# Input layer norm rebuilt as a deeper pipeline: four input slots, four PSUM transpose tiles, and reordered loads and engine steps

A Trainium2 kernel in raw Bass, reviewed for correctness before it was run.

## The reference

~~~python
import jax, jax.numpy as jnp
from jax import lax
import numpy as np
D_MODEL = 1024
BATCH = 1
SEQ = 2048
DEPTH = 1
DEC_BATCH = 1
DEC_SEQ = 32
PAST_LEN = 2048
CHUNK = 64
CONV_DIM = D_MODEL // 2
CONV_W = 3
N_HEADS = 8
HEAD_DIM = 64
ATT_DIM = N_HEADS * HEAD_DIM
QBLOCK = 128
FORGET_BIAS = 2.0
LN_EPS = 1e-5
ALPHA = (2.0 * DEPTH) ** 0.25
BETA = (8.0 * DEPTH) ** -0.25
IN_COLS = 4 * CONV_DIM + 3 * ATT_DIM + N_HEADS + ATT_DIM + 2 * D_MODEL
kernel_name = "hybrid_shortconv_fox_stream_step"
def _split_points():
    sizes = [CONV_DIM] * 4 + [ATT_DIM] * 3 + [N_HEADS, ATT_DIM]
    pts, acc = [], 0
    for s in sizes:
        acc += s
        pts.append(acc)
    return pts
def _layer_norm(x, g, b):
    xf = x.astype(jnp.float32)
    mu = jnp.mean(xf, axis=-1, keepdims=True)
    var = jnp.mean(jnp.square(xf - mu), axis=-1, keepdims=True)
    y = (xf - mu) * lax.rsqrt(var + LN_EPS) * g.astype(jnp.float32) + b.astype(jnp.float32)
    return y.astype(x.dtype)
def _fox_attention(q, k, v, cq, ck, q_offset):
    b, tq, h, dh = q.shape
    tk = k.shape[1]
    qb = min(QBLOCK, tq)
    nb = tq // qb
    scale = dh ** -0.5
    q_blocks = q.reshape(b, nb, qb, h, dh).swapaxes(0, 1)
    cq_blocks = cq.reshape(b, nb, qb, h).swapaxes(0, 1)
    q_pos = (q_offset + jnp.arange(tq, dtype=jnp.int32)).reshape(nb, qb)
    k_pos = jnp.arange(tk, dtype=jnp.int32)
    ck_t = ck.swapaxes(1, 2)
    def one_block(args):
        qblk, cblk, pblk = args
        logits = jnp.einsum('bqhd,bkhd->bhqk', qblk, k, preferred_element_type=jnp.float32) * scale
        logits = logits + cblk.swapaxes(1, 2)[..., None] - ck_t[:, :, None, :]
        mask = k_pos[None, :] <= pblk[:, None]
        logits = jnp.where(mask, logits, -jnp.inf)
        probs = jax.nn.softmax(logits, axis=-1)
        return jnp.einsum('bhqk,bkhd->bqhd', probs.astype(v.dtype), v)
    out = lax.map(one_block, (q_blocks, cq_blocks, q_pos))
    return out.swapaxes(0, 1).reshape(b, tq, h, dh)
def _trunk_layer(x, w_in, b_f, conv_w, w_proj_a, w_proj_b, w_out, ln_g, ln_b,
                 conv_prev, past_k, past_v, past_logf):
    bsz, t, _ = x.shape
    proj = x @ w_in
    x_a, gate_b, gate_c, z_a, q, k, v, f_logit, z_b, merge = jnp.split(proj, _split_points(), axis=-1)
    u = gate_c * x_a
    if conv_prev is None:
        conv_prev = jnp.zeros((bsz, CONV_W - 1, CONV_DIM), u.dtype)
    full = jnp.concatenate([conv_prev.astype(u.dtype), u], axis=1)
    conv = sum(full[:, i:i + t] * conv_w[i] for i in range(CONV_W))
    y_a = gate_b * conv * jax.nn.silu(z_a)
    new_conv = full[:, -(CONV_W - 1):]
    q = q.reshape(bsz, t, N_HEADS, HEAD_DIM)
    k = k.reshape(bsz, t, N_HEADS, HEAD_DIM)
    v = v.reshape(bsz, t, N_HEADS, HEAD_DIM)
    logf = jax.nn.log_sigmoid(f_logit.astype(jnp.float32) + b_f.astype(jnp.float32))
    if past_k is None:
        c_new = jnp.cumsum(logf, axis=1)
        keys, vals, ck, offset = k, v, c_new, 0
    else:
        c_past = jnp.cumsum(past_logf.astype(jnp.float32), axis=1)
        c_new = c_past[:, -1:] + jnp.cumsum(logf, axis=1)
        keys = jnp.concatenate([past_k.astype(k.dtype), k], axis=1)
        vals = jnp.concatenate([past_v.astype(v.dtype), v], axis=1)
        ck = jnp.concatenate([c_past, c_new], axis=1)
        offset = past_k.shape[1]
    att = _fox_attention(q, keys, vals, c_new, ck, offset).reshape(bsz, t, ATT_DIM)
    y_b = att * jax.nn.silu(z_b)
    g = jax.nn.sigmoid(merge)
    g_a, g_b = g[..., :D_MODEL], g[..., D_MODEL:]
    mixed = g_a * (y_a @ w_proj_a) + g_b * (y_b @ w_proj_b)
    sub = mixed @ w_out
    y = _layer_norm(ALPHA * x + sub, ln_g, ln_b)
    return y, k, v, logf.astype(x.dtype), new_conv
def _run_trunk(x, ln_in_g, ln_in_b, w_in, b_f, conv_w, w_proj_a, w_proj_b, w_out, ln_g, ln_b,
               cache_k=None, cache_v=None, cache_logf=None, state_conv=None):
    h = _layer_norm(x, ln_in_g, ln_in_b)
    ks, vs, lfs, cs = [], [], [], []
    for l in range(DEPTH):
        has_past = cache_k is not None
        h, k, v, lf, cv = _trunk_layer(
            h, w_in[l], b_f[l], conv_w[l], w_proj_a[l], w_proj_b[l], w_out[l], ln_g[l], ln_b[l],
            state_conv[l] if has_past else None,
            cache_k[l] if has_past else None,
            cache_v[l] if has_past else None,
            cache_logf[l] if has_past else None)
        ks.append(k); vs.append(v); lfs.append(lf); cs.append(cv)
    return h, jnp.stack(ks), jnp.stack(vs), jnp.stack(lfs), jnp.stack(cs)
def setup_inputs(seed: int = 0) -> dict:
    key = jax.random.key(seed)
    ks = jax.random.split(key, 18)
    n = jax.random.normal
    f32 = jnp.float32
    return {
        "x_prompt": n(ks[0], (BATCH, SEQ, D_MODEL), f32),
        "x_sample": n(ks[1], (DEC_BATCH, DEC_SEQ, D_MODEL), f32),
        "cache_k": n(ks[2], (DEPTH, DEC_BATCH, PAST_LEN, N_HEADS, HEAD_DIM), f32),
        "cache_v": n(ks[3], (DEPTH, DEC_BATCH, PAST_LEN, N_HEADS, HEAD_DIM), f32),
        "cache_logf": jax.nn.log_sigmoid(FORGET_BIAS + n(ks[4], (DEPTH, DEC_BATCH, PAST_LEN, N_HEADS), f32)),
        "state_conv": n(ks[5], (DEPTH, DEC_BATCH, CONV_W - 1, CONV_DIM), f32),
        "ln_in_g": 1.0 + 0.02 * n(ks[6], (D_MODEL,), f32),
        "ln_in_b": 0.02 * n(ks[7], (D_MODEL,), f32),
        "w_in": n(ks[8], (DEPTH, D_MODEL, IN_COLS), f32) * D_MODEL ** -0.5,
        "b_f": FORGET_BIAS + 0.1 * n(ks[9], (DEPTH, N_HEADS), f32),
        "conv_w": n(ks[10], (DEPTH, CONV_W, CONV_DIM), f32) * CONV_W ** -0.5,
        "w_proj_a": n(ks[11], (DEPTH, CONV_DIM, D_MODEL), f32) * (CONV_DIM ** -0.5 * BETA),
        "w_proj_b": n(ks[12], (DEPTH, ATT_DIM, D_MODEL), f32) * (ATT_DIM ** -0.5 * BETA),
        "w_out": n(ks[13], (DEPTH, D_MODEL, D_MODEL), f32) * (D_MODEL ** -0.5 * BETA),
        "ln_g": 1.0 + 0.02 * n(ks[14], (DEPTH, D_MODEL), f32),
        "ln_b": 0.02 * n(ks[15], (DEPTH, D_MODEL), f32),
    }
def reference(x_prompt, x_sample, cache_k, cache_v, cache_logf, state_conv,
              ln_in_g, ln_in_b, w_in, b_f, conv_w, w_proj_a, w_proj_b, w_out, ln_g, ln_b):
    y_prompt, k_prompt, v_prompt, logf_prompt, conv_prompt = _run_trunk(
        x_prompt, ln_in_g, ln_in_b, w_in, b_f, conv_w, w_proj_a, w_proj_b, w_out, ln_g, ln_b)
    y_sample, k_sample, v_sample, logf_sample, conv_sample = _run_trunk(
        x_sample, ln_in_g, ln_in_b, w_in, b_f, conv_w, w_proj_a, w_proj_b, w_out, ln_g, ln_b,
        cache_k, cache_v, cache_logf, state_conv)
    return (y_prompt, y_sample, k_prompt, v_prompt, logf_prompt, conv_prompt,
            k_sample, v_sample, logf_sample, conv_sample)
_drawn_inputs = setup_inputs
def setup_inputs(seed=0):
    import zlib
    import numpy as np
    out = dict(_drawn_inputs(seed))
    spreads = {}
    factors = {'cache_k': 6.839,
     'cache_v': 5.028,
     'cache_logf': 8.0,
     'state_conv': 4.178,
     'ln_g': 2.875,
     'ln_b': 2.865}
    for name, (base, spread) in spreads.items():
        noise = np.random.default_rng([zlib.crc32(name.encode()), seed]).standard_normal(out[name].shape)
        drawn = base * np.exp(spread * noise) if base else spread * noise
        out[name] = __import__('jax').numpy.asarray(drawn.astype(out[name].dtype))
    for name, factor in factors.items():
        out[name] = (out[name] * factor).astype(out[name].dtype)
    return out
~~~

## The kernel before

This version passed the check below.

Parts that the change does not touch are left out, as marked.

~~~python
from contextlib import ExitStack
import concourse.bass as bass
from concourse import mybir
F32 = mybir.dt.float32
F32R = mybir.dt.float32r
BF16 = mybir.dt.bfloat16
ALU = mybir.AluOpType
ACT = mybir.ActivationFunctionType
AX_X = mybir.AxisListType.X
P = 128
D = 1024
KT = D // P
SEQ = 2048
DEC = 32
PAST = 2048
T = SEQ + DEC
CH = 416
NCH = T // CH
SUB = CH // 4
TAIL = SEQ - (NCH - 1) * CH
H = 8
HD = 64
ATT = H * HD
CONV = 512
CW = 3
NB = SEQ // P
QW = 512
NQ = SEQ // QW
EPS = 1e-5
ALPHA = 2.0 ** 0.25
SCALE = HD ** -0.5
MASKED = -1e30
CKW = SEQ + PAST + DEC
N_TILES = 48
def build(nc, x_prompt, x_sample, cache_k, cache_v, cache_logf, state_conv, ln_in, w_tiles, w_f, b_f,
# ... lines 36 to 38 left out
    with ExitStack() as root:
        def dram(name, shape):
            return nc.dram_tensor(name, shape, F32, kind="Internal").ap()
        s = dict(
            h=dram("h_rows", (T, D)), qh=dram("q_hi", (ATT, T)), ql=dram("q_lo", (ATT, T)),
            kh=dram("k_hi", (ATT, T)), kl=dram("k_lo", (ATT, T)),
            vh=dram("v_hi", (T, ATT)), vl=dram("v_lo", (T, ATT)),
            zb=dram("silu_zb", (ATT, T)), g=dram("merge_gates", (2 * D, T)),
            yah=dram("ya_hi", (CONV, T)), yal=dram("ya_lo", (CONV, T)),
            ybh=dram("yb_hi", (ATT, T)), ybl=dram("yb_lo", (ATT, T)),
            ck=dram("forget_rows", (2, H, CKW)), sums=dram("sums", (H, SEQ)), rcps=dram("rcps", (H, SEQ)), mixed=dram("mixed", (D, T)),
        )
        with ExitStack() as ctx:
            hT_hi = ctx.enter_context(nc.sbuf_tensor("hT_hi", [P, KT, T], F32R))
            hT_lo = ctx.enter_context(nc.sbuf_tensor("hT_lo", [P, KT, T], F32R))
            input_norm(nc, root, s, hT_hi, hT_lo, x_prompt, x_sample, ln_in, ident)
            forget_gates(nc, root, s, hT_hi, hT_lo, w_f, b_f, cache_logf, ident, logf_prompt, logf_sample)
            projections(nc, root, s, hT_hi, hT_lo, w_tiles, conv_w, state_conv, ident,
                        k_prompt, v_prompt, k_sample, v_sample, conv_prompt, conv_sample)
        prompt_attention(nc, root, s, ident, causal)
        sample_attention(nc, root, s, cache_k, cache_v, ident, causal, blocks)
        merge(nc, root, s, wpa_tiles, wpb_tiles)
        output_norm(nc, root, s, w_out, ln_out, y_prompt, y_sample)
def tools(nc, ctx, root, tag):
    def sb(name, shape, dt=F32):
        return ctx.enter_context(nc.sbuf_tensor(f"{tag}_{name}", shape, dt))
    def pb(name, shape=(P, 512), dt=F32):
        return ctx.enter_context(nc.psum_tensor(f"{tag}_{name}", list(shape), dt))
    def sem(name):
        held.append(nc.alloc_semaphore(name=f"{tag}_{name}"))
        return held[-1]
    def clear():
        nc.clear_and_free_semaphores(held)
        nc.all_engine_barrier()
    held = []
    ctx.callback(clear)
    return sb, pb, sem
def settled(sp, passed):
    def wait(q, n):
        sp.wait_ge(q, n)
        if not isinstance(n, int):
            sp.sem_inc(passed, 1)
    return wait
def input_norm(nc, root, s, hT_hi, hT_lo, x_prompt, x_sample, ln_in, ident):
    with ExitStack() as ctx:
        sb, pb, sem = tools(nc, ctx, root, "ln0")
        x = sb("x", [P, 2, D])
        xn = sb("xn", [P, 2, D])
        h = sb("h", [P, 2, D])
        gain = sb("gain", [P, D])
        shift = sb("shift", [P, D])
        eye = sb("eye", [P, P])
        stats = sb("stats", [P, 2, 12])
        mv = sb("mv", [P, 2, 2])
        rstd = sb("rstd", [P, 2])
        nmr = sb("nmr", [P, 2])
        var = sb("var", [P, 2])
        power = sb("power", [P, 1])
        tp = [pb(f"tp{i}", (P, KT, P)) for i in range(2)]
        const_in = sem("const_in")
        x_in = [sem(f"x_in{i}") for i in range(2)]
        aux, aggr_done, passed, sp_passed = sem("aux"), sem("aggr"), sem("passed"), sem("sp_passed")
        stats_done, mv_done, rstd_done, coef_done = sem("stats"), sem("mv"), sem("rstd"), sem("coef")
        xn_done, gained, h_done, turned, hi_done, lo_done = (
            sem("xn"), sem("gained"), sem("h"), sem("turned"), sem("hi"), sem("lo"))
        h_out = [sem(f"h_out{i}") for i in range(2)]
        N = NB + 1
        block = ctx.enter_context(nc.Block())
        @block.sync
        def _(sp):
            wait = settled(sp, sp_passed)
            sp.dma_start(gain[:, :], ln_in[0:1, :].broadcast_to([P, D])).then_inc(const_in, 16)
            sp.dma_start(shift[:, :], ln_in[1:2, :].broadcast_to([P, D])).then_inc(const_in, 16)
            sp.dma_start(eye[:, :], ident).then_inc(const_in, 16)
            def load(t, b, rows):
                src = x_sample if rows == DEC else x_prompt[bass.ds(t * P, P), :]
                sp.dma_start(x[0:rows, b, :], src).then_inc(x_in[b], 16)
            def store(t, b, rows):
                wait(h_done, t + 1)
                sp.dma_start(s["h"][bass.ds(t * P, rows), :], h[0:rows, b, :]).then_inc(h_out[b], 16)
            load(0, 0, P)
            load(1, 1, P)
            with sp.Fori(0, 7) as i:
                for b in range(2):
                    store(2 * i + b, b, P)
                    wait(xn_done, 2 * i + b + 1)
                    load(2 * i + b + 2, b, P)
            store(14, 0, P)
            sp.wait_ge(xn_done, 15)
            load(16, 0, DEC)
            store(15, 1, P)
            store(16, 0, DEC)
            sp.wait_ge(h_out[0], 16 * 9)
            sp.wait_ge(h_out[1], 16 * 8)
        @block.vector
        def _(dve):
            def front(t, b, rows):
                r = slice(0, rows)
                dve.wait_ge(x_in[b], t * 8 + 16 - 8 * b)
                dve.bn_stats(stats[r, b, 0:6], x[r, b, 0:512])
                dve.bn_stats(stats[r, b, 6:12], x[r, b, 512:1024]).then_inc(stats_done, 1)
                dve.wait_ge(stats_done, t + 1)
                dve.sem_inc(passed, 1)
                dve.bn_aggr(mv[r, b, :], stats[r, b, :]).then_inc(aggr_done, 1)
                dve.wait_ge(aggr_done, t + 1)
                dve.tensor_scalar(var[r, b:b + 1], mv[r, b, 1:2], EPS, None, ALU.add).then_inc(mv_done, 1)
                dve.wait_ge(rstd_done, t + 1)
                dve.tensor_scalar(nmr[r, b:b + 1], mv[r, b, 0:1], rstd[r, b:b + 1], -1.0, ALU.mult, ALU.mult)\
                   .then_inc(coef_done, 1)
                dve.wait_ge(xn_done, t + 1)
                dve.tensor_tensor(xn[r, b, :], xn[r, b, :], gain[r, :], ALU.mult).then_inc(gained, 1)
            def low(t, b, rows):
                dve.wait_ge(hi_done, t + 1)
                tok = bass.ds(t * P, rows)
                dve.tensor_tensor(hT_lo[:, :, tok], tp[b][:, :, 0:rows], hT_hi[:, :, tok].bitcast(F32),
                                  ALU.subtract).then_inc(lo_done, 1)
            dve.wait_ge(const_in, 48)
            front(0, 0, P)
            with dve.Fori(0, 7) as i:
                front(2 * i + 1, 1, P)
                low(2 * i, 0, P)
                front(2 * i + 2, 0, P)
                low(2 * i + 1, 1, P)
            front(15, 1, P)
            low(14, 0, P)
            front(16, 0, DEC)
            low(15, 1, P)
            low(16, 0, DEC)
        @block.scalar
        def _(act):
            def norm(t, b, rows, first=False):
                r = slice(0, rows)
                act.wait_ge(coef_done, t + 1)
                if not first:
                    act.wait_ge(h_done, t - 1)
                act.activation(xn[r, b, :], x[r, b, :], ACT.Identity, bias=nmr[r, b:b + 1],
                               scale=rstd[r, b:b + 1]).then_inc(xn_done, 1)
            def high(t, b, rows):
                act.wait_ge(turned, t + 1)
                act.activation(hT_hi[:, :, bass.ds(t * P, rows)], tp[b][:, :, 0:rows], ACT.Copy)\
                   .then_inc(hi_done, 1)
            norm(0, 0, P, True)
            norm(1, 1, P, True)
            high(0, 0, P)
            with act.Fori(0, 7) as i:
                norm(2 * i + 2, 0, P)
                high(2 * i + 1, 1, P)
                norm(2 * i + 3, 1, P)
                high(2 * i + 2, 0, P)
            norm(16, 0, DEC)
            high(15, 1, P)
            high(16, 0, DEC)
        @block.gpsimd
        def _(pool):
            def add_shift(t, b, rows, first=False):
                r = slice(0, rows)
                pool.wait_ge(gained, t + 1)
                if not first:
                    pool.wait_ge(turned, t - 1)
                    pool.wait_ge(h_out[b], t * 8 - 8 * b)
                pool.tensor_tensor(h[r, b, :], xn[r, b, :], shift[r, :], ALU.add).then_inc(h_done, 1)
            def inverse_std(t, b, rows):
                r = slice(0, rows)
                pool.wait_ge(mv_done, t + 1)
                pool.tensor_tensor(rstd[r, b:b + 1], var[r, b:b + 1], power[r, :], ALU.pow).then_inc(rstd_done, 1)
            pool.memset(power[:, :], -0.5).then_inc(aux, 1)
            pool.wait_ge(aux, 1)
            pool.wait_ge(const_in, 48)
            inverse_std(0, 0, P)
            inverse_std(1, 1, P)
            add_shift(0, 0, P, True)
            inverse_std(2, 0, P)
            add_shift(1, 1, P, True)
            with pool.Fori(0, 6) as i:
                inverse_std(2 * i + 3, 1, P)
                add_shift(2 * i + 2, 0, P)
                inverse_std(2 * i + 4, 0, P)
                add_shift(2 * i + 3, 1, P)
            inverse_std(15, 1, P)
            add_shift(14, 0, P)
            inverse_std(16, 0, DEC)
            add_shift(15, 1, P)
            add_shift(16, 0, DEC)
        @block.tensor
        def _(pe):
            def turn(t, b, rows, first=False):
                pe.wait_ge(h_done, t + 1)
                if not first:
                    pe.wait_ge(lo_done, t - 1)
                for k in range(KT):
                    last = pe.transpose(tp[b][:, k, 0:rows], h[0:rows, b, k * P:(k + 1) * P], eye[0:rows, 0:rows])
                last.then_inc(turned, 1)
            pe.wait_ge(const_in, 48)
            turn(0, 0, P, True)
            turn(1, 1, P, True)
            with pe.Fori(0, 7) as i:
                turn(2 * i + 2, 0, P)
                turn(2 * i + 3, 1, P)
            turn(16, 0, DEC)
def forget_gates(nc, root, s, hT_hi, hT_lo, w_f, b_f, cache_logf, ident, logf_prompt, logf_sample):
    with ExitStack() as ctx:
        sb, pb, sem = tools(nc, ctx, root, "fg")
        wf = sb("wf", [P, KT, H])
        wf_hi = sb("wf_hi", [P, KT, P], F32R)
        wf_lo = sb("wf_lo", [P, KT, P], F32R)
        bias = sb("bias", [H, 1])
        eye = sb("eye", [P, P])
        past_rows = sb("past_rows", [P, NB, H])
        z = sb("z", [H, T])
        cum = sb("cum", [H, T])
        logf = sb("logf", [H, T])
        past = sb("past", [H, PAST])
        ones = sb("ones", [H, PAST])
        cum_past = sb("cum_past", [H, PAST])
        hi = sb("hi", [H, T], F32R)
        lo = sb("lo", [H, T], F32R)
        logf_rows = sb("logf_rows", [SUB, T // SUB, H])
        proj = [pb(f"proj{i}") for i in range(NCH)]
        tp = pb("tp")
        tq = [pb(f"tq{i}") for i in range(2)]
        loaded, zeroed, w_hi, w_lo, proj_done = sem("loaded"), sem("zeroed"), sem("w_hi"), sem("w_lo"), sem("proj")
        z_done, soft, logf_done, summed = sem("z"), sem("soft"), sem("logf"), sem("summed")
        past_turned, past_copied, rows_turned, rows_copied = (
            sem("past_turned"), sem("past_copied"), sem("rows_turned"), sem("rows_copied"))
        hi_done, lo_done, out, out_ck = sem("hi"), sem("lo"), sem("out"), sem("out_ck")
        ck = s["ck"]
        parts = [(cum_past, PAST, [(0, PAST, SEQ)]), (cum, T, [(0, SEQ, 0), (SEQ, T, SEQ + PAST)])]
        full = SEQ // SUB
        rest = SEQ - full * SUB
        block = ctx.enter_context(nc.Block())
        @block.sync
        def _(sp):
            sp.dma_start(wf[:, :, :], w_f).then_inc(loaded, 16)
            sp.dma_start(bias[:, :], b_f).then_inc(loaded, 16)
            sp.dma_start(eye[:, :], ident).then_inc(loaded, 16)
            sp.dma_start(past_rows[:, :, :], cache_logf.rearrange("(b p) h -> p b h", p=P)).then_inc(loaded, 16)
            n = 0
            for i, (_, _, cols) in enumerate(parts):
                sp.wait_ge(lo_done, i + 1)
                for a, b, at in cols:
                    sp.dma_start(ck[0, :, at:at + b - a], hi[:, a:b].bitcast(F32)).then_inc(out_ck, 16)
                    sp.dma_start(ck[1, :, at:at + b - a], lo[:, a:b].bitcast(F32)).then_inc(out_ck, 16)
                    n += 32
# ... lines 282 to 294 left out
        def _(dve):
# ... lines 296 to 308 left out
            dve.scalar_tensor_tensor(out=lo[:, 0:PAST], in0=cum_past[:, :], scalar=-8.0,
                                     in1=hi[:, 0:PAST].bitcast(F32), op0=ALU.mult, op1=ALU.subtract)\
               .then_inc(lo_done, 1)
            dve.wait_ge(soft, 3)
            dve.scalar_tensor_tensor(out=logf[:, :], in0=z[:, :], scalar=0.0, in1=cum[:, :],
# ... lines 314 to 320 left out
            dve.scalar_tensor_tensor(out=lo[:, :], in0=cum[:, :], scalar=-8.0, in1=hi[:, :].bitcast(F32),
                                     op0=ALU.mult, op1=ALU.subtract).then_inc(lo_done, 1)
            dve.wait_ge(rows_turned, 1)
            dve.tensor_copy(logf_rows[:, :, :], tp[0:SUB, 0:T // SUB * H].rearrange("p (a h) -> p a h", h=H))\
               .then_inc(rows_copied, 1)
        @block.scalar
        def _(act):
            act.wait_ge(summed, 1)
            act.activation(hi[:, 0:PAST], cum_past[:, :], ACT.Copy, scale=-8.0).then_inc(hi_done, 1)
            for n in range(NCH):
                act.wait_ge(proj_done, n + 1)
                act.activation(z[:, n * CH:(n + 1) * CH], proj[n][0:H, 0:CH], ACT.Identity,
                               bias=bias[:, :]).then_inc(z_done, 1)
            act.wait_ge(z_done, NCH)
            act.activation(cum[:, :], z[:, :], ACT.Abs).then_inc(soft, 1)
            act.wait_ge(soft, 1)
            act.activation(cum[:, :], cum[:, :], ACT.Exp, scale=-1.0).then_inc(soft, 1)
            act.wait_ge(soft, 2)
            act.activation(cum[:, :], cum[:, :], ACT.Ln, bias=1.0).then_inc(soft, 1)
            act.wait_ge(summed, 3)
            act.wait_ge(out_ck, 32)
            act.activation(hi[:, :], cum[:, :], ACT.Copy, scale=-8.0).then_inc(hi_done, 1)
        @block.tensor
        def _(pe):
# ... lines 345 to 352 left out
            for n in range(NCH):
                tok = slice(n * CH, (n + 1) * CH)
                project(pe, proj[n][:, 0:CH], [(wf_hi[:, k, :], wf_lo[:, k, :], hT_hi[:, k, tok], hT_lo[:, k, tok])
                                               for k in range(KT)]).then_inc(proj_done, 1)
            pe.wait_ge(logf_done, 1)
            for a in range(T // SUB):
# ... lines 359 to 366 left out
def projections(nc, root, s, hT_hi, hT_lo, w_tiles, conv_w, state_conv, ident,
                k_prompt, v_prompt, k_sample, v_sample, conv_prompt, conv_sample):
    with ExitStack() as ctx:
# ... lines 370 to 375 left out
        GAP = SEQ + CW - 1
        U = sb("u", [P, T + 2 * (CW - 1)])
# ... lines 378 to 396 left out
        def left(a, n):
            return 48 * a + 16 * (n // 2) + 16 if n % 2 == 0 else 32 * a + 16 * (n // 2) + 16
        def spans(n, shift):
            if n < NCH - 1:
                return [(slice(n * CH + shift, (n + 1) * CH + shift), slice(0, CH))]
# ... lines 402 to 405 left out
        def _(sp):
            wait = settled(sp, sp_passed)
            sp.dma_start(w[:, 0], w_tiles[0]).then_inc(w_in[0], 16)
            sp.dma_start(w[:, 1], w_tiles[1]).then_inc(w_in[1], 16)
            sp.dma_start(eye[:, :], ident).then_inc(const_in, 16)
            sp.dma_start(cw[:, :, :], conv_w).then_inc(const_in, 16)
            for q in (*a_out, *b_out, *c_out, tail_out):
                sp.sem_inc(q, 16)
            sp.sem_inc(frames_out, 16)
            def next_w(t, b):
                wait(w_lo_done, t + 1)
                sp.dma_start(w[:, b], w_tiles[bass.ds(t + 2, 1)].rearrange("a p k n -> (a p) k n"))\
                  .then_inc(w_in[b], 16)
            def rows_out(dst, n, a=None, t=None):
                if a is None:
                    wait(bank_free[n], t + 2)
                else:
                    wait(a_done, 5 * a + n + 1)
                sp.dma_start(dst, out_a[:, n % 2, 0:CH].bitcast(F32)).then_inc(a_out[n % 2], 16)
            def lows_out(dst, t, n, done=None):
                if done is None:
                    wait(bank_free[n], t + 2)
# ... lines 428 to 430 left out
            def tokens_out(dst, dst_sample, cols, c, n):
# ... lines 432 to 440 left out
                sp.dma_start(dst[at:at + m * SUB, cols].rearrange("(a p) c -> p a c", p=SUB), src[:, 0:m, :])\
                  .then_inc(tail_out, 16)
                sp.dma_start(dst[at + m * SUB:SEQ, cols], src[0:r, m, :]).then_inc(tail_out, 16)
                sp.dma_start(dst_sample[:, cols], src[r:SUB, m, :]).then_inc(c_out[n % 2], 16)
            with sp.Fori(0, 4) as j:
                ch = bass.ds(j * P, P)
# ... lines 447 to 500 left out
        def _(pe):
            def chunk(t, b, n):
# ... lines 503 to 505 left out
                project(pe, bank[n][:, 0:CH], [(w_hi[:, b, k, :], w_lo[:, b, k, :], hT_hi[:, k, toks(n)],
                                                hT_lo[:, k, toks(n)]) for k in range(KT)]).then_inc(proj_done, 1)
            def turn(j, b, n):
                if b == 0:
                    pe.wait_ge(full_done, 5 * j + n + 1)
# ... lines 511 to 519 left out
                last.then_inc(turned, 1)
            pe.wait_ge(const_in, 32)
            with pe.Fori(0, 8) as i:
                for b in range(2):
# ... lines 524 to 545 left out
        def _(act):
            def high_w(t, b):
                act.wait_ge(w_in[b], 8 * t + 16 - 8 * b)
                act.wait_ge(proj_done, 5 * t - 5)
                act.activation(w_hi[:, b], w[:, b], ACT.Copy).then_inc(w_hi_done, 1)
            def through(t, n, a, func):
                act.wait_ge(proj_done, 5 * t + n + 1)
# ... lines 553 to 557 left out
            def keep_full(t, c, n, done):
                act.wait_ge(proj_done, 5 * t + n + 1)
                act.wait_ge(turned, 5 * c + n + 1 if n == 0 else 5 * c + n)
                return act.activation(full_t[:, n % 2, :], bank[n][:, 0:CH], ACT.Copy).then_inc(done, 1)
            def rows_c(c, n):
                act.wait_ge(turned, 5 * c + n + 2)
# ... lines 564 to 572 left out
            act.wait_ge(w_in[0], 16)
            act.activation(w_hi[:, 0], w[:, 0], ACT.Copy).then_inc(w_hi_done, 1)
            act.wait_ge(w_in[1], 16)
            act.activation(w_hi[:, 1], w[:, 1], ACT.Copy).then_inc(w_hi_done, 1)
            with act.Fori(0, 4) as j:
                for n in range(NCH):
                    act.wait_ge(proj_done, 20 * j + n + 1)
                    act.wait_ge(gated, 5 * j + n + 1)
                    act.activation(xa[:, toks(n)], bank[n][:, 0:CH], ACT.Copy).then_inc(bank_free[n], 1)
                high_w(4 * j + 2, 0)
                high_w(4 * j + 3, 1)
# ... lines 584 to 587 left out
                for n in range(NCH):
# ... lines 589 to 593 left out
                    act.wait_ge(a_out[n % 2], left(j, n))
                    act.activation(out_a[:, n % 2, 0:CH], full_t[:, n % 2, :], ACT.Copy).then_inc(a_done, 1)
                high_w(4 * j + 5, 1)
            act.wait_ge(b_done, 20)
            with act.Fori(0, 4) as j:
                for n in range(NCH):
# ... lines 600 to 602 left out
                    else:
                        act.wait_ge(bank_free[n - 2], 18 + 2 * j)
                    through(16 + 2 * j, n, 4 + 2 * j, ACT.Copy).then_inc(a_done, 1)
                    if n:
                        rows_c(2 * j, n - 1).then_inc(c_done, 1)
# ... lines 608 to 622 left out
            with act.Fori(0, 4) as j:
                for n in range(NCH):
                    if n >= 2:
                        act.wait_ge(bank_free[n - 2], 26 + 2 * j)
                    else:
                        act.wait_ge(b_done, 40)
                        act.wait_ge(bank_free[4 - n], 24 + 2 * j)
                    through(24 + 2 * j, n, 12 + 2 * j, ACT.Copy).then_inc(a_done, 1)
                high_w(26 + 2 * j, 0)
                for n in range(NCH):
# ... lines 633 to 645 left out
        def _(dve):
            dve.memset(U[:, 0:CW - 1], 0.0).then_inc(edges, 1)
            dve.wait_ge(edges, 1)
            dve.wait_ge(const_in, 32)
            def low(n, a, b, src, rows, width):
                dve.wait_ge(a_done, 5 * a + n + 1)
                dve.wait_ge(b_out[n % 2], left(b, n))
                return dve.tensor_tensor(out_b[0:rows, n % 2, 0:width], src,
                                         out_a[0:rows, n % 2, 0:width].bitcast(F32), ALU.subtract)
            with dve.Fori(0, 4) as j:
# ... lines 656 to 667 left out
                L = T + CW - 1
                tap = cw[:, bass.ds(j, 1), :].rearrange("p j w -> p (j w)")
                dve.tensor_scalar(conv[:, :], U[:, 0:L], tap[:, 0:1], None, ALU.mult).then_inc(conv_done, 1)
                for x in range(1, CW):
                    dve.wait_ge(conv_done, 3 * j + x + 1)
# ... lines 673 to 675 left out
                for n in range(NCH + 1):
# ... lines 677 to 686 left out
                    if n:
                        low(n - 1, j, j, full_t[:, (n - 1) % 2, :], P, CH).then_inc(b_done, 1)
            with dve.Fori(0, 4) as j:
                for n in range(NCH):
                    low(n, 4 + 2 * j, 4 + 2 * j, bank[n][:, 0:CH], P, CH).then_inc(bank_free[n], 1)
                for n in range(NCH):
                    low(n, 5 + 2 * j, 5 + 2 * j, turn_bank[0:SUB, :], SUB, 4 * P).then_inc(b_done, 1)
            with dve.Fori(0, 4) as j:
                for n in range(NCH):
                    low(n, 12 + j, 12 + j, bank[n][:, 0:CH], P, CH).then_inc(bank_free[n], 1)
def prompt_attention(nc, root, s, ident, causal):
    with ExitStack() as ctx:
        sb, pb, sem = tools(nc, ctx, root, "at")
        HR = HD + 4
# ... lines 701 to 709 left out
        RING = 4
# ... lines 711 to 750 left out
        NS = len(steps)
        ends = [steps.index((q, 4 * q + 3)) for q in range(NQ)]
        units = [(i, c) for i in range(NB) for c in range(i // 4 + 1)]
        NU = len(units)
        LEAD = 3
        POOLS = 4
        def step_units(st):
            return range(min(NU, st * 4 // 3), min(NU, (st + 1) * 4 // 3))
        INVERT = 13
        FINISH = {14 + 6 * q + 2 * x: (q, x) for x in range(3) for q in range(NQ)}
        FINISH_LOW = {st + 5: q for st, (q, x) in FINISH.items() if x == 0}
        TURN = 31
# ... lines 763 to 786 left out
        def _(sp):
            wait = settled(sp, sp_passed)
            sp.dma_start(eye[:, :], ident).then_inc(const_in, 16)
            sp.dma_start(mask[:, :], causal).then_inc(const_in, 16)
            for q in y_out:
                sp.sem_inc(q, 16)
# ... lines 793 to 823 left out
            def rcp_rows(h):
# ... lines 825 to 830 left out
                wait(rcp_out, 16 * h + 16)
                sp.dma_start(rcp_all[:, :], row.broadcast_to([HD, SEQ])).then_inc(rcp_in, 16)
            def head(h, b, more=True, most=True):
                before = not isinstance(h, int) or h > 0
                if more:
                    wait(pv_done, NS * h + RING)
                    load_main(h + 1, 1 - b)
                if most:
                    load_max(h + 2, b)
                sp.dma_start(zb[:, b], s["zb"][bass.ds(h * HD, HD), 0:SEQ]).then_inc(zb_in[b], 16)
                if before:
                    rcp_rows(h - 1)
# ... lines 843 to 872 left out
        def _(pe):
# ... lines 874 to 902 left out
            def unit(h, b, u):
# ... lines 904 to 916 left out
                last.then_inc(unit_done, 1)
            def turn(h):
                pe.wait_ge(split, h + 1)
                pe.transpose(m_bank[0][0:2 * NB, 0:P], neg_max[:, :].bitcast(F32), eye[:, :]).then_inc(turned, 1)
            def head(h, b, more=True, ahead=True):
                for st in range(NS):
                    if st + LEAD < NS:
# ... lines 924 to 944 left out
        def _(act):
# ... lines 946 to 957 left out
            def copy_rows(h, b):
                act.wait_ge(turned, h + 1)
                if not isinstance(h, int) or h:
                    act.wait_ge(m_in[1 - b], used(h - 1, 1 - b, 32))
                act.activation(neg_rows[:, :], m_bank[0][0:2 * NB, 0:P], ACT.Copy).then_inc(rows_done, 1)
            def head(h, b, more=True):
                for st in range(NS):
                    probs(h, st)
# ... lines 966 to 969 left out
            def upper(h, b, q):
                act.wait_ge(y_gated, NQ * h + q + 1)
                act.wait_ge(y_out[q % 2], 64 * h + 32 * (q // 2) + 16)
                act.activation(y_hi[:, q % 2, :], y[0:HD, b, q * QW:(q + 1) * QW], ACT.Copy).then_inc(yh_done, 1)
            copy_rows(0, 0)
            head(0, 0)
# ... lines 976 to 984 left out
        def _(dve):
            dve.wait_ge(const_in, 32)
            dve.tensor_copy(eye_b[:, :], eye[:, :]).then_inc(consts, 1)
            dve.tensor_copy(mask_b[:, :], mask[:, :]).then_inc(consts, 1)
            scale, gate, lower = finishing(dve)
            def low(h, st):
                if st % POOLS == POOLS - 1:
                    return
# ... lines 993 to 1004 left out
            def whole_max(h):
# ... lines 1006 to 1009 left out
                dve.wait_ge(maxed, 2 * h + 1)
                dve.tensor_scalar(neg_max[:, 0:NB], row_max[:, :], -1.0, None, ALU.mult).then_inc(maxed, 1)
                dve.wait_ge(maxed, 2 * h + 2)
                dve.scalar_tensor_tensor(out=neg_max[:, NB:2 * NB], in0=row_max[:, :], scalar=-1.0,
# ... lines 1014 to 1020 left out
            def invert(h):
# ... lines 1022 to 1024 left out
                dve.reciprocal(rcp[:, :], sums[:, :]).then_inc(rcp_done, 1)
            def head(h, b, more=True):
                for st in range(NS):
                    if st + 1 < NS:
# ... lines 1029 to 1065 left out
        def _(pool):
            pool.memset(v_hi[:, :, :, HD:P].bitcast(F32), 1.0).then_inc(ones_set, 1)
            pool.memset(v_lo[:, :, :, HD:P].bitcast(F32), 0.0).then_inc(ones_set, 1)
            pool.memset(piece_max[:, :, :], -3e38).then_inc(ones_set, 1)
            def low(h, st):
                q, kb = steps[st]
                cols = slice(max(0, kb - 4 * q) * P, QW)
# ... lines 1073 to 1091 left out
def sample_attention(nc, root, s, cache_k, cache_v, ident, causal, blocks):
    with ExitStack() as ctx:
        sb, pb, sem = tools(nc, ctx, root, "sa")
        NK = NB + 1
        KEYS = NK * P
        PAIRS = H // 2
        HQ = H * DEC
# ... lines 1099 to 1141 left out
        NEW = slice(PAST, PAST + DEC)
        block = ctx.enter_context(nc.Block())
        @block.sync
        def _(sp):
            wait = settled(sp, sp_passed)
            def load(t, b):
                rows = slice(t * P, (t + 1) * P) if isinstance(t, int) else bass.ds(t * P, P)
                sp.dma_start(k_rows[:, b], cache_k[rows, :]).then_inc(k_in[b], 16)
                sp.dma_start(v_rows[:, b], cache_v[rows, :]).then_inc(v_in[b], 16)
            sp.dma_start(eye[:, :], ident).then_inc(const_in, 16)
            load(0, 0)
            load(1, 1)
            sp.dma_start(mask[:, :], causal).then_inc(const_in, 16)
            sp.dma_start(pick32[:, :], blocks).then_inc(const_in, 16)
            sp.dma_start(zb[:, :, :], s["zb"][:, SEQ:T].rearrange("(a p) q -> p a q", p=P)).then_inc(const_in, 16)
            sp.wait_ge(zeroed, 7)
            sp.wait_ge(ck_set, 1)
# ... lines 1159 to 1189 left out
        def _(act):
            act.sem_inc(k_lo_done, 2)
            with act.Fori(0, NB // 2) as i:
                for b in range(2):
                    t = 2 * i + b
                    act.wait_ge(turned, t + 1)
                    act.activation(kT_hi[:, :, bass.ds(t * P, P)], t_bank[b][:, :].rearrange("p (a c) -> p a c", a=PAIRS),
                                   ACT.Copy).then_inc(k_hi_done, 1)
                    act.wait_ge(v_in[b], 16 * i + 16)
                    act.activation(v_hi[:, bass.ds(t, 1), :].rearrange("p a c -> p (a c)"), v_rows[:, b], ACT.Copy)\
                       .then_inc(v_hi_done, 1)
            act.wait_ge(m_turned, 1)
            act.activation(neg_rows[:, :], t_bank[0][0:4, 0:P], ACT.Copy).then_inc(rows_done, 1)
            for kb in range(NK):
                r = kb % 2
# ... lines 1205 to 1209 left out
            act.wait_ge(y_done, 3)
            act.activation(y_hi[:, :, :], y[:, :, :], ACT.Copy).then_inc(yh_done, 1)
        @block.vector
        def _(dve):
            dve.memset(ck[:, :].bitcast(F32), 1.0).then_inc(ck_set, 1)
            dve.memset(pick[:, :].bitcast(F32), 0.0).then_inc(consts, 1)
            dve.wait_ge(const_in, 64)
            dve.wait_ge(consts, 1)
            dve.tensor_copy(pick[0:2 * H, :], pick32[:, :]).then_inc(consts, 1)
            dve.tensor_copy(eye_b[:, :], eye[:, :]).then_inc(consts, 1)
            for h in range(H):
                dve.tensor_copy(mask_b[:, h, :], mask[:, 0:DEC]).then_inc(consts, 1)
# ... lines 1222 to 1240 left out
            dve.wait_ge(maxed, 1)
            dve.tensor_scalar(neg_max[:, 0:2], row_max[:, :], -1.0, None, ALU.mult).then_inc(maxed, 1)
            dve.wait_ge(maxed, 2)
            dve.scalar_tensor_tensor(out=neg_max[:, 2:4], in0=row_max[:, :], scalar=-1.0,
                                     in1=neg_max[:, 0:2].bitcast(F32), op0=ALU.mult, op1=ALU.subtract)\
               .then_inc(split, 1)
            for kb in range(NK):
                r = kb % 2
                dve.wait_ge(p_done, kb + 1)
                dve.tensor_tensor(p_lo[:, r, :], p[:, r, :], p_hi[:, r, :].bitcast(F32), ALU.subtract).then_inc(lo_done, 1)
            dve.wait_ge(pv_done, NK)
            dve.reciprocal(rcp[:, :], sum_bank[:, 0:HQ]).then_inc(rcp_done, 1)
# ... lines 1253 to 1263 left out
        def _(pe):
            pe.wait_ge(const_in, 64)
            with pe.Fori(0, NB // 2) as i:
                for b in range(2):
# ... lines 1268 to 1294 left out
            pe.wait_ge(split, 1)
            pe.transpose(t_bank[0][0:4, 0:P], neg_max[:, :].bitcast(F32), eye[:, :]).then_inc(m_turned, 1)
            pe.wait_ge(m_in, 64)
            pe.wait_ge(v_lo_done, NB)
# ... lines 1299 to 1313 left out
            def values(kb):
                pe.wait_ge(lo_done, kb + 1)
                r = kb % 2
                first, final = kb == 0, kb == NK - 1
# ... lines 1318 to 1330 left out
def merge(nc, root, s, wpa_tiles, wpb_tiles):
    with ExitStack() as ctx:
        sb, pb, sem = tools(nc, ctx, root, "mg")
        YT = CONV // P
# ... lines 1335 to 1349 left out
        NI = D // P
        block = ctx.enter_context(nc.Block())
        @block.sync
        def _(sp):
# ... lines 1354 to 1358 left out
            def load_gates(i, n, r):
                for x in range(2):
                    sp.dma_start(gates[:, r, x], s["g"][bass.ds(i * P + x * D, P), n * CH:(n + 1) * CH])\
                      .then_inc(g_in[r], 16)
            def store(i, n, r):
                c = 5 * i + n
                wait(added, c + 1)
                sp.dma_start(s["mixed"][bass.ds(i * P, P), n * CH:(n + 1) * CH], mixed[:, r]).then_inc(m_out[r], 16)
            load_w(0, 0)
            for n in range(NCH):
# ... lines 1369 to 1372 left out
                if n == 0:
                    load_w(1, 1)
                    load_gates(0, 0, 0)
                    load_gates(0, 1, 1)
            def tile(i, b, more=True, most=True):
                for n in range(NCH):
                    r = (b * NCH + n) % 2
# ... lines 1380 to 1396 left out
        def _(act):
            for i in range(2):
                act.wait_ge(w_in[i], 32)
                act.activation(w_hi[:, i], w[:, i], ACT.Copy).then_inc(w_hi_done, 1)
            with act.Fori(0, NI // 2 - 1) as j:
                for b in range(2):
                    i = 2 * j + b
                    act.wait_ge(w_in[b], 32 * j + 64)
                    act.wait_ge(proj_done, 5 * i + 5)
                    act.activation(w_hi[:, b], w[:, b], ACT.Copy).then_inc(w_hi_done, 1)
        @block.gpsimd
        def _(pool):
            def low_w(i, b):
                pool.wait_ge(w_hi_done, i + 1)
                pool.tensor_tensor(w_lo[:, b], w[:, b], w_hi[:, b].bitcast(F32), ALU.subtract).then_inc(w_lo_done, 1)
            def tile(i, b, most=True):
                for n in range(NCH):
                    r = (b * NCH + n) % 2
# ... lines 1415 to 1472 left out
def output_norm(nc, root, s, w_out, ln_out, y_prompt, y_sample):
    with ExitStack() as ctx:
# ... lines 1475 to 1501 left out
        N = NB + 1
        block = ctx.enter_context(nc.Block())
        @block.sync
        def _(sp):
            wait = settled(sp, sp_passed)
            def load(t, b, rows):
                sp.dma_start(m[b][:, :, 0:rows], s["mixed"][:, bass.ds(t * P, rows)].rearrange("(k p) t -> p k t", p=P))\
                  .then_inc(m_in[b], 16)
            def load_h(t, b, rows):
                sp.dma_start(h[0:rows, b], s["h"][bass.ds(t * P, rows), :]).then_inc(h_in[b], 16)
            def store(t, b, rows):
                wait(y_done, t + 1)
                to = y_sample if rows == DEC else y_prompt[bass.ds(t * P, P), :]
# ... lines 1515 to 1521 left out
            load_h(1, 1, P)
            sp.dma_start(gain[:, :], ln_out[0:1, :].broadcast_to([P, D])).then_inc(const_in, 16)
            sp.dma_start(shift[:, :], ln_out[1:2, :].broadcast_to([P, D])).then_inc(const_in, 16)
            def turn(t, b, rows, next_rows):
# ... lines 1526 to 1654 left out
def kernel(**inputs):
# ... lines 1656 to 1667 left out
    feed = dict(
# ... lines 1669 to 1676 left out
        blocks=np.tile(np.repeat(np.eye(H, dtype=np.float32), DEC, axis=1), (2, 1)),
# ... lines 1678 to 1684 left out
    args = {n: nc.dram_tensor(n, x.shape, mybir.dt.from_np(x.dtype), kind="ExternalInput").ap()
            for n, x in feed.items()}
    args |= {n: nc.dram_tensor(n, x, F32, kind="ExternalOutput").ap() for n, x in shapes.items()}
# ... lines 1688 to 1696 left out
~~~

## The change

The change deepens the pipeline of the input layer norm. Token tiles now rotate through four `x` slots and four `tp` PSUM tiles, so loads run further ahead and the transposes wait less on the hi/lo split. The vector work is cut into `stat`, `times_gain`, `coef` and `low`, so that the statistics of tile t+1 overlap the normalisation of tile t and the split of tile t-2. The first token tile is meant to reach the queue ahead of the constants, so that statistics can start early.

~~~diff
--- before.py
+++ after.py
@@ -81,9 +81,9 @@
     return wait
 def input_norm(nc, root, s, hT_hi, hT_lo, x_prompt, x_sample, ln_in, ident):
     with ExitStack() as ctx:
         sb, pb, sem = tools(nc, ctx, root, "ln0")
-        x = sb("x", [P, 2, D])
+        x = sb("x", [P, 4, D])
         xn = sb("xn", [P, 2, D])
         h = sb("h", [P, 2, D])
         gain = sb("gain", [P, D])
         shift = sb("shift", [P, D])
@@ -93,11 +93,11 @@
         rstd = sb("rstd", [P, 2])
         nmr = sb("nmr", [P, 2])
         var = sb("var", [P, 2])
         power = sb("power", [P, 1])
-        tp = [pb(f"tp{i}", (P, KT, P)) for i in range(2)]
+        tp = [pb(f"tp{i}", (P, KT, P)) for i in range(4)]
         const_in = sem("const_in")
-        x_in = [sem(f"x_in{i}") for i in range(2)]
+        x_in = [sem(f"x_in{i}") for i in range(4)]
         aux, aggr_done, passed, sp_passed = sem("aux"), sem("aggr"), sem("passed"), sem("sp_passed")
         stats_done, mv_done, rstd_done, coef_done = sem("stats"), sem("mv"), sem("rstd"), sem("coef")
         xn_done, gained, h_done, turned, hi_done, lo_done = (
             sem("xn"), sem("gained"), sem("h"), sem("turned"), sem("hi"), sem("lo"))
@@ -109,132 +109,150 @@
             wait = settled(sp, sp_passed)
             sp.dma_start(gain[:, :], ln_in[0:1, :].broadcast_to([P, D])).then_inc(const_in, 16)
             sp.dma_start(shift[:, :], ln_in[1:2, :].broadcast_to([P, D])).then_inc(const_in, 16)
             sp.dma_start(eye[:, :], ident).then_inc(const_in, 16)
-            def load(t, b, rows):
+            def load(t, rows=P, slot=None):
                 src = x_sample if rows == DEC else x_prompt[bass.ds(t * P, P), :]
-                sp.dma_start(x[0:rows, b, :], src).then_inc(x_in[b], 16)
-            def store(t, b, rows):
+                sp.dma_start(x[0:rows, slot, :], src).then_inc(x_in[slot], 16)
+            def store(t, b, rows=P):
                 wait(h_done, t + 1)
                 sp.dma_start(s["h"][bass.ds(t * P, rows), :], h[0:rows, b, :]).then_inc(h_out[b], 16)
-            load(0, 0, P)
-            load(1, 1, P)
-            with sp.Fori(0, 7) as i:
-                for b in range(2):
-                    store(2 * i + b, b, P)
-                    wait(xn_done, 2 * i + b + 1)
-                    load(2 * i + b + 2, b, P)
-            store(14, 0, P)
-            sp.wait_ge(xn_done, 15)
-            load(16, 0, DEC)
-            store(15, 1, P)
+            for t in range(4):
+                load(t, P, t)
+                if t == 0:
+                    sp.dma_start(gain[:, :], ln_in[0:1, :].broadcast_to([P, D])).then_inc(const_in, 16)
+                    sp.dma_start(shift[:, :], ln_in[1:2, :].broadcast_to([P, D])).then_inc(const_in, 16)
+                    sp.dma_start(eye[:, :], ident).then_inc(const_in, 16)
+            with sp.Fori(0, 3) as i:
+                for c in range(4):
+                    wait(xn_done, 4 * i + c + 1)
+                    load(4 * i + c + 4, P, c)
+                    store(4 * i + c, c % 2)
+            sp.wait_ge(xn_done, 13)
+            load(16, DEC, 0)
+            for t in range(12, 16):
+                store(t, t % 2)
             store(16, 0, DEC)
             sp.wait_ge(h_out[0], 16 * 9)
             sp.wait_ge(h_out[1], 16 * 8)
         @block.vector
         def _(dve):
-            def front(t, b, rows):
-                r = slice(0, rows)
-                dve.wait_ge(x_in[b], t * 8 + 16 - 8 * b)
-                dve.bn_stats(stats[r, b, 0:6], x[r, b, 0:512])
-                dve.bn_stats(stats[r, b, 6:12], x[r, b, 512:1024]).then_inc(stats_done, 1)
+            def stat(t, c, rows=P):
+                r, b = slice(0, rows), c % 2
+                dve.wait_ge(x_in[c], t * 4 + 16 - 4 * c)
+                dve.bn_stats(stats[r, b, 0:6], x[r, c, 0:512])
+                dve.bn_stats(stats[r, b, 6:12], x[r, c, 512:1024]).then_inc(stats_done, 1)
                 dve.wait_ge(stats_done, t + 1)
                 dve.sem_inc(passed, 1)
                 dve.bn_aggr(mv[r, b, :], stats[r, b, :]).then_inc(aggr_done, 1)
                 dve.wait_ge(aggr_done, t + 1)
                 dve.tensor_scalar(var[r, b:b + 1], mv[r, b, 1:2], EPS, None, ALU.add).then_inc(mv_done, 1)
+            def coef(t, c, rows=P):
+                r, b = slice(0, rows), c % 2
                 dve.wait_ge(rstd_done, t + 1)
                 dve.tensor_scalar(nmr[r, b:b + 1], mv[r, b, 0:1], rstd[r, b:b + 1], -1.0, ALU.mult, ALU.mult)\
                    .then_inc(coef_done, 1)
+            def times_gain(t, c, rows=P):
+                r, b = slice(0, rows), c % 2
                 dve.wait_ge(xn_done, t + 1)
                 dve.tensor_tensor(xn[r, b, :], xn[r, b, :], gain[r, :], ALU.mult).then_inc(gained, 1)
-            def low(t, b, rows):
+            def low(t, c, rows=P):
                 dve.wait_ge(hi_done, t + 1)
                 tok = bass.ds(t * P, rows)
-                dve.tensor_tensor(hT_lo[:, :, tok], tp[b][:, :, 0:rows], hT_hi[:, :, tok].bitcast(F32),
+                dve.tensor_tensor(hT_lo[:, :, tok], tp[c][:, :, 0:rows], hT_hi[:, :, tok].bitcast(F32),
                                   ALU.subtract).then_inc(lo_done, 1)
+            def step(t, c, next_rows=P):
+                stat(t + 1, (c + 1) % 4, next_rows)
+                times_gain(t, c)
+                coef(t + 1, (c + 1) % 4, next_rows)
+                if not isinstance(t, int) or t >= 2:
+                    low(t - 2, (c + 2) % 4)
+            stat(0, 0)
+            coef(0, 0)
             dve.wait_ge(const_in, 48)
-            front(0, 0, P)
-            with dve.Fori(0, 7) as i:
-                front(2 * i + 1, 1, P)
-                low(2 * i, 0, P)
-                front(2 * i + 2, 0, P)
-                low(2 * i + 1, 1, P)
-            front(15, 1, P)
-            low(14, 0, P)
-            front(16, 0, DEC)
-            low(15, 1, P)
+            step(0, 0)
+            step(1, 1)
+            with dve.Fori(0, 3) as i:
+                for c in range(4):
+                    step(4 * i + c + 2, (c + 2) % 4)
+            step(14, 2)
+            step(15, 3, DEC)
+            times_gain(16, 0, DEC)
+            low(14, 2)
+            low(15, 3)
             low(16, 0, DEC)
         @block.scalar
         def _(act):
-            def norm(t, b, rows, first=False):
-                r = slice(0, rows)
+            def norm(t, c, rows=P):
+                r, b = slice(0, rows), c % 2
                 act.wait_ge(coef_done, t + 1)
-                if not first:
+                if not isinstance(t, int) or t >= 2:
                     act.wait_ge(h_done, t - 1)
-                act.activation(xn[r, b, :], x[r, b, :], ACT.Identity, bias=nmr[r, b:b + 1],
+                act.activation(xn[r, b, :], x[r, c, :], ACT.Identity, bias=nmr[r, b:b + 1],
                                scale=rstd[r, b:b + 1]).then_inc(xn_done, 1)
-            def high(t, b, rows):
+            def high(t, c, rows=P):
                 act.wait_ge(turned, t + 1)
-                act.activation(hT_hi[:, :, bass.ds(t * P, rows)], tp[b][:, :, 0:rows], ACT.Copy)\
+                act.activation(hT_hi[:, :, bass.ds(t * P, rows)], tp[c][:, :, 0:rows], ACT.Copy)\
                    .then_inc(hi_done, 1)
-            norm(0, 0, P, True)
-            norm(1, 1, P, True)
-            high(0, 0, P)
-            with act.Fori(0, 7) as i:
-                norm(2 * i + 2, 0, P)
-                high(2 * i + 1, 1, P)
-                norm(2 * i + 3, 1, P)
-                high(2 * i + 2, 0, P)
+            norm(0, 0)
+            norm(1, 1)
+            with act.Fori(0, 3) as i:
+                for c in range(4):
+                    norm(4 * i + c + 2, (c + 2) % 4)
+                    high(4 * i + c, c)
+            norm(14, 2)
+            high(12, 0)
+            norm(15, 3)
+            high(13, 1)
             norm(16, 0, DEC)
-            high(15, 1, P)
+            for t in (14, 15):
+                high(t, t % 4)
             high(16, 0, DEC)
         @block.gpsimd
         def _(pool):
-            def add_shift(t, b, rows, first=False):
-                r = slice(0, rows)
+            def add_shift(t, c, rows=P):
+                r, b = slice(0, rows), c % 2
                 pool.wait_ge(gained, t + 1)
-                if not first:
+                if not isinstance(t, int) or t >= 2:
                     pool.wait_ge(turned, t - 1)
                     pool.wait_ge(h_out[b], t * 8 - 8 * b)
                 pool.tensor_tensor(h[r, b, :], xn[r, b, :], shift[r, :], ALU.add).then_inc(h_done, 1)
-            def inverse_std(t, b, rows):
-                r = slice(0, rows)
+            def inverse_std(t, c, rows=P):
+                r, b = slice(0, rows), c % 2
                 pool.wait_ge(mv_done, t + 1)
                 pool.tensor_tensor(rstd[r, b:b + 1], var[r, b:b + 1], power[r, :], ALU.pow).then_inc(rstd_done, 1)
             pool.memset(power[:, :], -0.5).then_inc(aux, 1)
             pool.wait_ge(aux, 1)
+            inverse_std(0, 0)
             pool.wait_ge(const_in, 48)
-            inverse_std(0, 0, P)
-            inverse_std(1, 1, P)
-            add_shift(0, 0, P, True)
-            inverse_std(2, 0, P)
-            add_shift(1, 1, P, True)
-            with pool.Fori(0, 6) as i:
-                inverse_std(2 * i + 3, 1, P)
-                add_shift(2 * i + 2, 0, P)
-                inverse_std(2 * i + 4, 0, P)
-                add_shift(2 * i + 3, 1, P)
-            inverse_std(15, 1, P)
-            add_shift(14, 0, P)
+            for t in range(2):
+                inverse_std(t + 1, t + 1)
+                add_shift(t, t)
+            with pool.Fori(0, 3) as i:
+                for c in range(4):
+                    inverse_std(4 * i + c + 3, (c + 3) % 4)
+                    add_shift(4 * i + c + 2, (c + 2) % 4)
+            inverse_std(15, 3)
+            add_shift(14, 2)
             inverse_std(16, 0, DEC)
-            add_shift(15, 1, P)
+            add_shift(15, 3)
             add_shift(16, 0, DEC)
         @block.tensor
         def _(pe):
-            def turn(t, b, rows, first=False):
+            def turn(t, c, rows=P):
                 pe.wait_ge(h_done, t + 1)
-                if not first:
-                    pe.wait_ge(lo_done, t - 1)
+                if not isinstance(t, int) or t >= 4:
+                    pe.wait_ge(lo_done, t - 3)
                 for k in range(KT):
-                    last = pe.transpose(tp[b][:, k, 0:rows], h[0:rows, b, k * P:(k + 1) * P], eye[0:rows, 0:rows])
+                    last = pe.transpose(tp[c][:, k, 0:rows], h[0:rows, c % 2, k * P:(k + 1) * P],
+                                        eye[0:rows, 0:rows])
                 last.then_inc(turned, 1)
             pe.wait_ge(const_in, 48)
-            turn(0, 0, P, True)
-            turn(1, 1, P, True)
-            with pe.Fori(0, 7) as i:
-                turn(2 * i + 2, 0, P)
-                turn(2 * i + 3, 1, P)
+            for t in range(4):
+                turn(t, t)
+            with pe.Fori(1, 4) as i:
+                for c in range(4):
+                    turn(4 * i + c, c)
             turn(16, 0, DEC)
 def forget_gates(nc, root, s, hT_hi, hT_lo, w_f, b_f, cache_logf, ident, logf_prompt, logf_sample):
     with ExitStack() as ctx:
         sb, pb, sem = tools(nc, ctx, root, "fg")
~~~

## The check

The check is the build for the chip, then a run in the instruction-level simulator with its race detector on. The run must end, and the outputs must be finite and agree with the reference within bounds. The ways it can end:

A. it passes
B. a data race: two accesses to the same memory (SBUF, PSUM or DRAM) that nothing orders, a PSUM bank conflict among them
C. a semaphore race: a wait that different increments can meet, or an increment or clear that is not ordered with a wait and can change what the wait sees
D. deadlock or hang: instructions wait on each other for ever, whether the build finds the cycle, the simulator stops, or the run times out
E. NaN or inf turns up in an output or on the way
F. wrong values: finite, but they differ from the reference by more than the check allows
G. a read of memory that was never written or still holds another tile's data, or an access out of bounds
H. the build refuses the kernel: no space, an operand or instruction that the hardware rules do not allow, or a check of the builder such as low-precision accumulation
I. the chip stops the program with an error

## The review, before the run

**Constants `gain`, `shift`, `eye` (least trusted).** The three `dma_start` lines directly after `wait = settled(sp, sp_passed)` are unchanged context, so they still run. The new prologue issues the same three again under `if t == 0:`, after `load(0, P, 0)`. The sync engine therefore issues gain, shift, eye, x0, gain, shift, eye, x1, x2, x3, with no wait in between.

- Each constant is written twice, and nothing orders the two writes. The Trainium skill's "DMA: Bandwidth & Descriptors" says two DMAs through the same engine or queue are not ordered in their writes, and that only a completed semaphore wait orders them.
- `const_in` now receives 6 × 16 = 96, but vector, gpsimd and tensor all still do `wait_ge(const_in, 48)`. Even if the queue were FIFO, 48 covers only the first set.
- The reads of `gain[r, :]` in `times_gain`, `shift[r, :]` in `add_shift` and `eye[0:rows, 0:rows]` in `turn` are then not ordered with the second set of writes by that wait.
- If completions may interleave, 48 can also be met by a mix of both sets, which is a semaphore ambiguity as well.
- Nobody waits for 96.

Both sets carry the same bytes, so the values would be right. A race detector judges ordering, not values. The second write of `gain` is issued long before any wait on 48 can pass, so the overlapping writes should be reported first.

**`x` slots.** Tile t uses slot t % 4. `t * 4 + 16 - 4 * c` gives 16 for t = c and 32 for t = c + 4, up to 80 for t = 16, which matches the loads. Each reload waits for `xn_done` of the tile leaving the slot. That also covers `bn_stats`, through `coef_done`. Safe.

**`stats`, `mv`, `var`, `rstd`, `nmr` (two slots).** `stat(t+1)` follows `times_gain(t-1)`, which waited for `xn_done` ≥ t. So `norm(t-1)`, and before it `coef(t-1)` and `inverse_std(t-1)`, are finished. `inverse_std(t+1)` inherits this through `mv_done`. `coef(t+1)` follows the wait for `xn_done` ≥ t+1. Safe.

**`xn`, `h`.** `norm(t)` waits for `h_done` ≥ t-1. `add_shift(t)` waits for `turned` ≥ t-1 and `h_out[b]` ≥ 8t - 8b, which is 16 per earlier store of that parity. The final counts of 9 and 8 stores match 16·9 and 16·8. Safe.

**`tp`.** Each tile is 8 × 128 × 4 B = 4 KiB, or two banks. Four tiles fill exactly 16 KiB, and the next phase allocates only after this context closes. `turn(t)` waits for `lo_done` ≥ t-3, so `low(t-4)`, and `high(t-4)` before it, have finished with that tile. Safe.

**Trip counts.**
- Vector: step 0, 1, then 2–13, then 14, 15, and `times_gain(16)`; `low` covers 0–16.
- Scalar: `norm` and `high` each cover 0–16.
- Gpsimd: `inverse_std` and `add_shift` each cover 0–16.
- Tensor: 0–3, 4–15, 16.
- Sync: loads 0–3, 4–15, 16; stores 0–11, 12–15, 16.

**Deadlock.** `inverse_std(t+1)` needs `stat(t+1)`, which precedes `times_gain(t)`; `add_shift(t)` follows that. `high(t-2)` follows `norm(t)`, whose coefficients come from step t-1. `load(t+4)` needs `xn_done` ≥ t+1 and, for t ≥ 1, follows `store(t-1)`, which needs `h_done` ≥ t. No cycle found.

**Space and shapes.** hT hi and lo take about 130 KiB and the rest about 41 KiB, under the usable SBUF. The DEC rows for tile 16 are passed consistently, and its slot and `tp` index are both 0. The arithmetic is unchanged.

Chances: A 4%, B 63%, C 27%, D 2%, E 0.5%, F 1%, G 1%, H 1%, I 0.5%.
Forecast: B.

## The result

The version failed with a data race.

~~~text
RaceCondition: Single-core race (core 0)
WRITE(ln0_gain) without proper synchronization with prior op WRITE(ln0_gain) that updates ln0_const_in to 16, but this WRITE only waited on ln0_const_in >= 0. Both are SDMA packets (numbered per (queue, engine) ring, over the whole run, in the order their producers registered them): prior is packets on HWDGE queue of SP (qSPDynamicHW) engines 0,1,2,3,4,5,6,7,8,9,10,11,12,13,14,15 (#0 on engine 0); current is packets on HWDGE queue of SP (qSPDynamicHW) engines 0,1,2,3,4,5,6,7,8,9,10,11,12,13,14,15 (#4 on engine 0): same ring (engine 0), but no packet from #0 up to (not including) #4 carries DMB [cut]
Prior Instruction I-52 :  SP DMACopy out=[dt.float32@ln0_gain_set:[[1024, 128], [1, 1024]]] in=[dt.float32@ln_in_set:[[0, 128], [1, 1024]]] queue=qSPDynamicHW mode=Copy oob_is_err=True cce_op=AluOpType.bypass single_packet=False ant_dge_precooked=True  update:S[ln0_const_in]+=16
Current Instruction I-56 :  SP DMACopy out=[dt.float32@ln0_gain_set:[[1024, 128], [1, 1024]]] in=[dt.float32@ln_in_set:[[0, 128], [1, 1024]]] queue=qSPDynamicHW mode=Copy oob_is_err=True cce_op=AluOpType.bypass single_packet=False ant_dge_precooked=True  update:S[ln0_const_in]+=16
~~~

## The repair

A later version passed the same check. Against the failing version:

~~~diff
--- before.py
+++ after.py
@@ -101,21 +101,18 @@
         stats_done, mv_done, rstd_done, coef_done = sem("stats"), sem("mv"), sem("rstd"), sem("coef")
         xn_done, gained, h_done, turned, hi_done, lo_done = (
             sem("xn"), sem("gained"), sem("h"), sem("turned"), sem("hi"), sem("lo"))
         h_out = [sem(f"h_out{i}") for i in range(2)]
         N = NB + 1
         block = ctx.enter_context(nc.Block())
         @block.sync
         def _(sp):
             wait = settled(sp, sp_passed)
-            sp.dma_start(gain[:, :], ln_in[0:1, :].broadcast_to([P, D])).then_inc(const_in, 16)
-            sp.dma_start(shift[:, :], ln_in[1:2, :].broadcast_to([P, D])).then_inc(const_in, 16)
-            sp.dma_start(eye[:, :], ident).then_inc(const_in, 16)
             def load(t, rows=P, slot=None):
                 src = x_sample if rows == DEC else x_prompt[bass.ds(t * P, P), :]
                 sp.dma_start(x[0:rows, slot, :], src).then_inc(x_in[slot], 16)
             def store(t, b, rows=P):
                 wait(h_done, t + 1)
                 sp.dma_start(s["h"][bass.ds(t * P, rows), :], h[0:rows, b, :]).then_inc(h_out[b], 16)
             for t in range(4):
                 load(t, P, t)
                 if t == 0:
~~~

## Why

**The fault.** The change puts the constant loads inside the prologue, after the first token tile, but leaves the old loads standing above it. The sync engine first runs these context lines:

`sp.dma_start(gain[:, :], ln_in[0:1, :].broadcast_to([P, D])).then_inc(const_in, 16)`

`sp.dma_start(shift[:, :], ln_in[1:2, :].broadcast_to([P, D])).then_inc(const_in, 16)`

`sp.dma_start(eye[:, :], ident).then_inc(const_in, 16)`

Then, in `for t in range(4):`, it runs `load(t, P, t)`. Under `if t == 0:` it issues the same three transfers again. The queue order is gain, shift, eye, x tile 0, gain, shift, eye, x tiles 1 to 3. There is no wait among them.

**How the message arises.** Counting from the first gain load as I-52, shift is I-53, eye is I-54, x tile 0 is I-55 and the second gain load is I-56. The message names I-52 and I-56, both writing `ln0_gain`. Its packet numbers agree, with #0 and #4 on engine 0 of the same SP ring.

Ordering the second write would need a wait showing the first transfer complete. The message says that write "only waited on ln0_const_in >= 0", so there was none. Sharing a ring does not help, because the message looks for a DMB between the packets and finds none. The Trainium skill's page "DMA: Bandwidth & Descriptors" says the same: transfers on one engine or queue may finish their writes out of order, and the ordering a kernel author has is the completion semaphore. Equal bytes in both writes do not matter to a check on ordering.

**What else the duplicate broke.** `const_in` receives 6 × 16 = 96, while vector, gpsimd and tensor each use `wait_ge(const_in, 48)`. With six transfers in flight, 48 no longer means that one complete set has landed. By the code, that wait therefore did not order the reads of `gain`, `shift` and `eye` after the second set either. The printed output holds one finding, so no run shows whether it would have reported those reads or the ambiguous count.

**The repair.** The whole printed diff is the deletion of the first three constant loads. The set after `load(0, P, 0)` remains, so each constant is written once. `const_in` reaches exactly 3 × 16 = 48, and the existing waits again mean that all three transfers have landed. This is a cure: the second writer is gone, and the surplus increments go with it.

Everything else in the change is kept: four `x` slots, four `tp` tiles, the split vector steps and the new loop bounds. That version passed, so none of these four had a part in the failure.

Deleting the second set instead would also leave one write and a total of 48. It would put the constants back ahead of the first token tile (not run). Raising the waits to 96 would order the readers but leave the two writes unordered with each other (not run).

## On a chip

The two writes carry identical bytes, so their order alone would not change values. "DMA: Bandwidth & Descriptors" in the Trainium skill says that later transfers on a shared semaphore can fill a count before an earlier one has fully landed, so tensor's wait for 48 out of 96 could pass with part of a constant not yet in SBUF. This rests on that page and on the code; no chip run is shown.

## The review in hindsight

The review found the fault and chose the right letter. The deciding step was to read the unchanged lines after `wait = settled(sp, sp_passed)` together with the added ones and write out the full issue order, "gain, shift, eye, x0, gain, shift, eye, x1, x2, x3, with no wait in between". The message's instruction and packet numbers match that list.

It also separated values from ordering: "Both sets carry the same bytes", yet "A race detector judges ordering, not values". It argued that the two writes would be reported before the readers, since they are issued before any wait on 48 can pass. The message is indeed a write against a write of `ln0_gain`.

The places it closed as safe (slots, PSUM tiles, trip counts, deadlock, space) are borne out, since the repair leaves them unchanged and passes. One point could have been firmer: it left the mixed count at "If completions may interleave", although the skill page states that they may.

## What to carry to other kernels

When a change moves a load, check the unchanged lines for the original: a diff that only adds the new place leaves two writers. Add up the increments on the load's semaphore and compare the total with every wait; 96 against 48 exposes the duplicate without a run. Two DMAs on one HWDGE queue that write the same bytes still need a semaphore wait between them, whatever data they carry.
